# A change to a kernel

A Trainium2 kernel in raw Bass. Each change is traced through the code before it is run; then its result is given, and at the end why.

## The inputs

From the reference program:

~~~python
D_MODEL = 1024
BATCH = 1
SEQ = 256
DEPTH = 2
CHUNK = 64
NORM_EPS = 1e-6
A_HEAD_DIM = 64
A_WIDTH = D_MODEL // 2
A_HEADS = A_WIDTH // A_HEAD_DIM
A_DECAY_LORA = 64
A_ICLR_LORA = 64
A_VRES_LORA = 32
A_GATE_LORA = 128
A_GN_EPS = 64e-5
B_HEAD_DIM = 128
B_WIDTH = D_MODEL // 2
B_HEADS = B_WIDTH // B_HEAD_DIM
B_CONV = 4
EVEN_IN = 3 * A_WIDTH + 4 * B_WIDTH + 2 * B_HEADS
MIX_WIDTH = A_WIDTH + B_WIDTH
C_HEAD_DIM = 64
C_HEADS = D_MODEL // C_HEAD_DIM
C_WIDTH = C_HEADS * C_HEAD_DIM
C_WINDOW_CHUNKS = 8
C_MAX_REL = 256
D_FF = 4 * D_MODEL
PLE_DIM = 256
N_EVEN = (DEPTH + 1) // 2
N_ODD = DEPTH // 2
GRID_W = 64
CTX_LEN = 256
HEAD_DIM = 64
Q_BLOCK = 128
ROPE_THETA = 10000.0
EPS = 1e-6
MIX_HALF = D_MODEL // 2
NA_HEADS = MIX_HALF // HEAD_DIM
NA_WIN_R = 8
NA_WIN_C = 16
DA_VDIM = 2 * HEAD_DIM
DA_HEADS = MIX_HALF // DA_VDIM
GQA_Q_HEADS = MIX_HALF // HEAD_DIM
GQA_KV_HEADS = GQA_Q_HEADS // 4
HY_WIDTH = MIX_HALF
HY_EMB_DIM = 33
HY_FILTER_ORDER = 64
def setup_inputs(seed=0):
    out = dict(first_inputs(seed))
    for name, value in second_inputs(seed + 1).items():
        if name != "x":
            out[name + "_2"] = value
    return out
def setup_inputs(seed=0):
    import zlib
    import numpy as np
    out = dict(_drawn_inputs(seed))
    spreads = {}
    factors = {'rwkv_w1': 5.432,
     'rwkv_w2': 5.354,
     'rwkv_k_k': 3.618,
     'rwkv_ln_g': 2.963,
     'rwkv_ln_b': 6.437,
     'gdn_norm_g': 2.847,
     'attn_q_g': 8.0,
     'attn_k_g': 8.0,
     'ffn_conv_b_2': 8.0,
     'na_q_gain_2': 8.0,
     'na_k_gain_2': 8.0,
     'na_rpb_2': 200.0,
     'da_q_gain_2': 8.0,
     'da_k_gain_2': 8.0,
     'da_lambda_q1_2': 8.0,
     'da_lambda_k1_2': 6.979,
     'da_lambda_q2_2': 8.0,
     'da_lambda_k2_2': 8.0,
     'da_subln_gain_2': 6.721,
     'gqa_q_gain_2': 8.0,
     'gqa_k_gain_2': 8.0,
     'hy_conv_b_2': 5.446,
     'hy_freq_2': 8.0}
    for name, (base, spread) in spreads.items():
        noise = np.random.default_rng([zlib.crc32(name.encode()), seed]).standard_normal(out[name].shape)
        drawn = base * np.exp(spread * noise) if base else spread * noise
        out[name] = jnp.asarray(drawn.astype(out[name].dtype))
    for name, factor in factors.items():
        out[name] = (out[name] * factor).astype(out[name].dtype)
    return out
~~~

## The kernel

This version passes the check below. Parts that the changes do not touch are left out, as marked.

~~~python
from contextlib import ExitStack
import math
import numpy as np
import concourse.bass as bass
from concourse import mybir
ACT = mybir.ActivationFunctionType
ALU = mybir.AluOpType
AX = mybir.AxisListType
F32 = mybir.dt.float32
P = 128
D = 1024
KT = D // P
# ... lines 13 to 57 left out
def neighbour_table(rpb):
    c = np.arange(64)
    start = np.clip(c - 8, 0, 48)[:, None]
    inside = (c[None, :] >= start) & (c[None, :] < start + 16)
    off = np.clip(c[None, :] - c[:, None] + 15, 0, 30)
    rows = np.arange(4)
    t = rpb[:, (rows[None, :] - rows[:, None] + 7)[:, None, :, None], off[None, :, None, :]]
    t = np.where(inside[None, None, :, None, :], t, NEG).reshape(8, 2, P, SEQ)
    return np.ascontiguousarray(t.transpose(2, 1, 0, 3).reshape(P, -1), np.float32)
def hyena_constants():
    n = SEQ
    t = np.linspace(0.0, 1.0, n, dtype=np.float32)[:, None]
    w = 2.0 * math.pi * np.arange(n, dtype=np.float32)[:, None] / n
    f = np.linspace(1e-4, 15, 16, dtype=np.float32)[None, :]
    z = np.concatenate([t, np.cos(f * w), -np.sin(f * w)], -1)
    zt = np.zeros((P, n))
    zt[:33] = z.T
    deltas = np.linspace(math.log(1e-2) / 1.5, math.log(1e-2) / 0.3, 512, dtype=np.float32)
    decay = np.exp(-t * np.abs(deltas))
    back = decay.copy()
    back[0] = 0.0
    dec = np.concatenate([decay.reshape(2, P, 512), back.reshape(2, P, 512)], 0).transpose(1, 0, 2).reshape(P, -1)
    tt = np.arange(n)[:, None].astype(np.float64)
    ff = np.arange(n + 1)[None, :].astype(np.float64)
    ang = 2 * np.pi * tt * ff / (2 * n)
    fre, fim = np.cos(ang), -np.sin(ang)
    fwd = np.zeros((P, 2, 2 * n + P))
    turn = fim[:, :P].copy()
    turn[:, 0] = fre[:, n]
    fwd[:, :, :n] = fre[:, :n].reshape(2, P, n).transpose(1, 0, 2)
    fwd[:, :, n:2 * n] = fim[:, :n].reshape(2, P, n).transpose(1, 0, 2)
    fwd[:, :, 2 * n:] = turn.reshape(2, P, P).transpose(1, 0, 2)
    cf = np.full((n, 1), 2.0)
    cf[0] = 1.0
    ire = cf * fre[:, :n].T / (2 * n)
    iim = cf * fim[:, :n].T / (2 * n)
    iim[0] = fre[:, n] / (2 * n)
    inv = np.concatenate([ire.reshape(2, P, n), iim.reshape(2, P, n)], 0).transpose(1, 0, 2)
    return (np.ascontiguousarray(np.concatenate([zt, dec], 1), np.float32),
# ... lines 97 to 105 stand in the diff
                + [(f"pproj{i}", 2048)] + [(f"pgate{i}.{h}", 4096) for h in range(2)])
    def ffn(i):
        return ([(f"cup{i}.{n}", 4096) for n in range(11)]
                + [(f"cdown{i}.{s}.{h}.{n}", 4096 if n < 2 else 3072) for s in range(2 - i) for n in range(3) for h in range(2)])
    plan += mlp(0) + [(f"qkv{i}", 4096) for i in range(6)] + [(f"aout{i}", 4096) for i in range(2)] + mlp(1)
    plan += [(f"win{i}", 4096) for i in (3, 4, 0, 1, 2, 5)] + [(f"wout{i}", 4096) for i in range(2)] + ffn(0)
    plan += [("hin1", 4096), ("hfilter", 3 * 64 + 1024), ("hin2", 4096), ("gq", 4096), ("gkv", 8 * 256), ("hin0", 4096)]
    plan += [(f"oout{i}", 4096) for i in range(2)] + ffn(1)
    return plan
COLS = {}
def column_plan():
    at, out = 0, {}
    for name, n in (("mix0", 8), ("mix1", 8), ("ffn0", 8), ("ffn1", 8), ("mu_proj", 12), ("mu_keep", 12), ("mu_lora", 24),
                    ("w0", 4), ("a0", 4), ("k_k", 4), ("k_a", 4), ("r_k", 4), ("conv", 48), ("attn_q", 1), ("attn_k", 1),
                    ("c", 16), ("fconv_w0", 66), ("fconv_b0", 22), ("fconv_w1", 66), ("fconv_b1", 22),
                    ("na_q", 1), ("na_k", 1), ("da_q", 1), ("da_k", 1), ("lam", 4), ("subln", 1), ("gqa_q", 1), ("gqa_k", 1),
                    ("hconv_w", 36), ("hconv_b", 12), ("hb", 3), ("hfreq", 1), ("hskip", 4), ("bada0", 48), ("bada1", 48)):
        out[name] = (at, n)
        at += n
    return out, at
ROWS = (("ln_g", 512), ("ln_b", 512), ("gdn_g", 128), ("a_log", 4), ("dt", 4), ("ple0", 1024), ("ple1", 1024))
def row_plan():
    at, out = 0, {}
    for name, n in ROWS:
        out[name] = (at, n)
        at += n
    return out, at
LOADS = ("x0", "x1", "ident", "colp", "const", "start", "mix_rows", "ctx", "ple0", "rel", "ple1", "even", "bias", "odd", "rows", "gates")
CPLAN, NCOL = column_plan()
RPLAN, NROW = row_plan()
CONST = shape_constants()
KPLAN = {}
_at = 0
for _k, _v in CONST.items():
    KPLAN[_k] = (_at, _v.shape[1])
    _at += _v.shape[1]
NCONST = _at
class Steps:
    def __init__(self, eng, done, marks, by=1):
# ... lines 145 to 149 left out
    def wait_ge(self, sem, n):
        key = str(sem)
        if n > self.seen.get(key, 0):
            self.eng.wait_ge(sem, n)
            self.seen[key] = n
    def mark(self, *names):
        for name in names:
            self.marks[name] = (self.done, self.n)
def build(nc, T, out, counts):
    with ExitStack() as ctx:
# ... lines 160 to 184 left out
        SCW = sb("SCW", [P, KT, 54])[:, :, :]
# ... lines 186 to 217 left out
        def at(name):
            if name not in marks:
                unknown.add(name)
                return 0
            return marks[name][1]
# ... lines 223 to 250 left out
        def pe_feature_block(wname, label, tok=SEQ, kt=KT, tiles=4, act_of=None, m0=0, col=None, after=None):
# ... lines 252 to 255 left out
            for m in range(tiles):
# ... lines 257 to 264 left out
                elif m % per == per - 1:
# ... lines 266 to 269 left out
        def pe_token_blocks(wnames, kts, label, lhs, tiles=2):
# ... lines 271 to 273 left out
            for wname, kt in zip(wnames, kts):
                w = weight(wname)[:, 0:kt * 512].rearrange("p (k c) -> p k c", k=kt)
                for t in range(tiles):
# ... lines 277 to 282 left out
                    elif k0 + kt == total:
# ... lines 284 to 365 left out
        def dve_left_sums(label, n, a, S, bufs=2):
# ... lines 367 to 433 left out
        def pe_seven_rows(label, names, groups, S, T, act_of, n, seq=None, between={}):
# ... lines 435 to 477 left out
        def dve_row_sums(label, q, names, cols, S, which, prev=None):
# ... lines 479 to 608 left out
        def pe_head_norm(label, sq, n, which="head_ones"):
# ... lines 610 to 875 left out
        def pe_ada(j, b=None):
            q = j % 12
            ps = open_bank(f"ada{j}", b)
            w = weight(f"ada{j // 12}.{q}").rearrange("p (k c) -> p k c", k=KT)
            for k in range(KT):
                r = 32 * (k % 4)
                last = mm(ps[r:r + 32, :], SCW[:, k, 22 - 2 * q:54 - 2 * q], w[:, k, :], k < 4, k >= 4)
            weight_used(last, f"ada{j // 12}.{q}")
            pe.mark(f"ada{j}")
        def dve_ada(j):
            ps = full(dve, f"ada{j}")
            if j % 12 == 0:
                if j:
                    dve.wait_ge(tensor_done, at(f"mod{j // 12 - 1}"))
                nc.vector.tensor_copy(ADR, ps[:, :]).then_inc(vector_done, dve.one())
            else:
                dve.wait_ge(vector_done, dve.n)
                tt(ADR, ADR, ps[:, :], ALU.add).then_inc(vector_done, dve.one())
            dve.mark(f"read ada{j}", f"ada row{j}")
        def pe_mod(i):
            pe.wait_ge(vector_done, at(f"ada row{12 * i + 11}"))
            ps = open_bank(f"mod{i}")
            for m in range(4):
                last = mm(ps[:, 32 * m:32 * m + 32], ADR[:, m * P:(m + 1) * P], K("ada_sum"), True, True)
            last.then_inc(tensor_done, pe.one())
            pe.mark(f"mod{i}")
        def dve_mod(i):
            ps = full(dve, f"mod{i}")
            src = ps[:, 0:P].rearrange("p (m c) -> p m c", m=4)[:, :, 0:24].rearrange("p m (j s) -> p j m s", s=2)
            bias = C(f"bada{i}", 0, 48).rearrange("p (j m) -> p j m", m=4).unsqueeze(3).broadcast_to([P, 12, 4, 2])
            tt(MOD[:, i].rearrange("p (j m) s -> p j m s", m=4), src, bias, ALU.add).then_inc(vector_done, dve.one())
            dve.wait_ge(vector_done, dve.n)
            dve.mark(f"read mod{i}")
            for m in (1, 4):
                c = MOD[:, i, 8 * m:8 * m + 8, :]
                ts(c, c, 1.0, None, ALU.add).then_inc(vector_done, dve.one())
            dve.wait_ge(vector_done, dve.n)
            dve.mark(f"mod{i} ready")
        def pe_lora_up():
            pe.wait_ge(scalar_done, at("lora hid"))
            w = weight("lora_out")[:, 0:1536].rearrange("p (k c) -> p k c", k=3)
# ... lines 917 to 929 left out
            pe.mark("slot of lora_out")
# ... lines 931 to 959 left out
        def pe_bgate(t):
            if t == 0:
                state["block"] = weight("bgate").rearrange("p (k c) -> p k c", k=KT)
# ... lines 963 to 965 left out
            if t:
                weight_used(last, "bgate")
# ... lines 968 to 970 left out
        def pe_bab():
            w = weight("bab")[:, 0:64].rearrange("p (k c) -> p k c", k=KT)
# ... lines 973 to 976 left out
            weight_used(last, "bab")
# ... lines 978 to 1058 left out
        def pe_bchunk_in(c):
            t, r = c // 2, slice(64 * (c % 2), 64 * (c % 2) + 64)
            pe.wait_ge(vector_done, at(f"bstate{c - 1}"))
            ps = open_bank(f"vn{c}")
            for h in range(4):
                last = mm(ps[r, h * P:(h + 1) * P], WT[:, t * 4 + h, r], SB_[:, h, :], True, True)
            last.then_inc(tensor_done, pe.one())
            pe.mark(f"vn{c}")
            state["ob"] = open_bank(f"ob{c}")
            for h in range(4):
                mm(state["ob"][r, h * P:(h + 1) * P], QD[:, t * 4 + h, r], SB_[:, h, :], h == 0, False)
        def pe_bchunk_out(c):
            t, r = c // 2, slice(64 * (c % 2), 64 * (c % 2) + 64)
            pe.wait_ge(vector_done, at(f"vn out{c}"))
            if c < 3:
                ps = open_bank(f"dsb{c}")
                for h in range(4):
                    last = mm(ps[:, h * P:(h + 1) * P], KD[r, t * 4 + h, :], VNb[r, h * P:(h + 1) * P], True, True)
                last.then_inc(tensor_done, pe.one())
                pe.mark(f"dsb{c}")
            ps = state["ob"] if c > 0 else open_bank(f"ob{c}")
            for h in range(4):
                last = mm(ps[r, h * P:(h + 1) * P], QK[r, t * 4 + h, :], VNb[r, h * P:(h + 1) * P], c == 0, True)
            last.then_inc(tensor_done, pe.one())
            pe.mark(f"ob{c}")
        def pe_mix():
            pe_feature_block("rkv1", "raw k")
            w = weight("lora_in")[:, 0:2048].rearrange("p (k c) -> p k c", k=KT)
            pe.wait_ge(vector_done, at("lora mixed1"))
            ps = open_bank("lora")
            for k in range(KT):
                for i in range(2):
                    r = slice(64 * i, 64 * i + 64)
                    last = mm(ps[r, 0:SEQ], w[:, k, r], MIXED[i][:, k, :], k == 0, k == KT - 1)
            last.then_inc(tensor_done, pe.one())
            pe.mark("lora wa")
            pe.wait_ge(vector_done, at("lora mixed2"))
            for k in range(KT):
                last = mm(ps[:, SEQ:512], w[:, k, P:SEQ], MIXED[2][:, k, :], k == 0, k == KT - 1)
# ... lines 1098 to 1103 stand in the diff
            def spread_keys():
                pe.wait_ge(vector_done, at("kk inv"))
                ps = [open_bank(f"kk wide{g}") for g in range(4)]
                for g in range(4):
                    r = slice(32 * g, 32 * g + 32)
# ... lines 1109 to 1116 stand in the diff
                for t in range(2):
                    pe_turn(f"{n}{t}", [src[:, g, t * P:(t + 1) * P] for g in range(4)])
# ... lines 1119 to 1126 stand in the diff
                pe.wait_ge(scalar_done, at("vt out"))
                for t in range(2):
                    ps = open_bank(f"lv{t}")
                    for hd in range(8):
                        for r in HALF:
                            last = mm(ps[r, hd * 64:hd * 64 + 64], LAK[r, slot8(t, hd), :], VT[r, t, hd * 64:hd * 64 + 64], True, True)
                    last.then_inc(tensor_done, pe.one())
                    pe.mark(f"lv{t}")
            def bonus():
                pe.wait_ge(vector_done, at("rkr"))
                ps = open_bank("bonus")
                for t in range(2):
                    for g in range(4):
                        last = mm(ps[:, t * 8 + 2 * g:t * 8 + 2 * g + 2], TMP[:, g, t * P:(t + 1) * P], K("head_pick32")[:, 0:2], True, True)
                last.then_inc(tensor_done, pe.one())
                pe.mark("bonus")
            for k in range(1, 6):
# ... lines 1144 to 1149 stand in the diff
                    elif k == 2:
                        own_values()
                    else:
                        bonus()
                        pe_bab()
                elif k == 4:
# ... lines 1156 to 1176 stand in the diff
                ps = open_bank(f"u{t}")
                for hd in range(8):
                    for r in HALF:
                        last = mm(ps[r, hd * 64:hd * 64 + 64], XT1[r, slot8(t, hd), :], LVT[r, t, hd * 64:hd * 64 + 64], True, True)
                last.then_inc(tensor_done, pe.one())
                pe.mark(f"u{t}")
            ps = [open_bank(f"apt{i}") for i in range(2)]
            for t in range(2):
                for g in range(4):
                    for h, i in ((0, 0), (1, 1), (1, 0), (0, 1)):
                        hd, to = 2 * g + h, slice((4 * t + g) * CH, (4 * t + g + 1) * CH)
                        last = mm(ps[i][HALF[h], to], AT_[HALF[i], t, hd * 64:hd * 64 + 64], XT1[HALF[i], slot8(t, hd), :], True, True)
            last.then_inc(tensor_done, pe.one())
# ... lines 1190 to 1212 stand in the diff
                for h in range(4):
                    for r in HALF:
                        last = mm(ps[r, h * P:(h + 1) * P], XT2[r, t * 4 + h, :], CVV[r, (4 * t + h) * P:(4 * t + h + 1) * P], True, True)
                last.then_inc(tensor_done, pe.one())
                pe.mark(f"ub{t}")
            ps = [open_bank(f"wb{i}") for i in range(2)]
            for n in range(8):
                for i, r in enumerate(HALF):
                    last = mm(ps[i][:, n * CH:(n + 1) * CH], KBP[r, n, :], XT2[r, n, :], True, True)
            last.then_inc(tensor_done, pe.one())
            pe.mark("wb0", "wb1")
# ... lines 1224 to 1233 stand in the diff
                m = 2 * h + j
                activation(dst[:, m, :], ps[:, j * SEQ:(j + 1) * SEQ], ACT.Identity, scale=C("mu_keep", 4 * i + m)).then_inc(scalar_done, act.one())
            act.mark(f"kept {n}.{h}")
        def act_bq(j):
            ps = full(act, f"bq.{j}")
            for i in range(2):
                m = 2 * j + i
                activation(cv(m), ps[:, i * SEQ:(i + 1) * SEQ], ACT.Identity, scale=C("conv", 36 + m)).then_inc(scalar_done, act.one())
            act.mark(f"bq kept{j}")
        def act_mix():
            for h in range(2):
                act_keep("k", 1, KF, h)
            ps = full(act, "lora")
            activation(LH[64:P, 0, :], ps[64:P, 0:SEQ], ACT.Copy).then_inc(scalar_done, act.one())
            activation(LH[0:64, 0, :], ps[0:64, 0:SEQ], ACT.Tanh).then_inc(scalar_done, act.one())
            activation(LH[:, 1, :], ps[:, SEQ:512], ACT.Sigmoid).then_inc(scalar_done, act.one())
            act.mark("read lora", "lora hid")
            act.wait_ge(vector_done, at("vn"))
            activation(SQK, VN1, ACT.Square).then_inc(scalar_done, act.one())
            act.mark("kk sq")
            act_keep("r", 0, R, 0)
            for h in range(2):
                ps = full(act, f"lora up0.{h}")
                for j in range(2):
                    m = 2 * h + j
                    activation(TMP[:, m, :], ps[:, j * SEQ:(j + 1) * SEQ], ACT.Sigmoid, bias=C("w0", m)).then_inc(scalar_done, act.one())
                act.mark(f"read lora up0.{h}")
            act.mark("lora sig0")
            for h in range(2):
                ps = full(act, f"lora up1.{h}")
                for j in range(2):
                    m = 2 * h + j
                    activation(AV[:, m, :], ps[:, j * SEQ:(j + 1) * SEQ], ACT.Sigmoid, bias=C("a0", m)).then_inc(scalar_done, act.one())
                act.mark(f"read lora up1.{h}")
            act.mark("lora sig1")
            for t in range(2):
                copy_out(act, f"gate a{t}", GA[:, t, :])
            ps = full(act, "kk ss")
            activation(INVK, ps[:, 0:SEQ], ACT.Sqrt, bias=K("eps")).then_inc(scalar_done, act.one())
# ... lines 1273 to 1291 left out
            for k in range(1, 6):
# ... lines 1293 to 1314 left out
                if k == 4:
# ... lines 1316 to 1321 left out
                    act.mark("v silu")
# ... lines 1323 to 1437 left out
            dve.wait_ge(vector_done, dve.n)
            tt(YA, YA, GA, ALU.mult).then_inc(vector_done, dve.one())
            dve.mark("ya src")
        def dve_bchunk_in(c):
            t, r = c // 2, slice(64 * (c % 2), 64 * (c % 2) + 64)
            if c == 0:
                nc.vector.tensor_copy(VNb[r, :], UB[r, t, :]).then_inc(vector_done, dve.one())
            else:
                ps = full(dve, f"vn{c}")
                tt(VNb[r, :], UB[r, t, :], ps[r, :], ALU.subtract).then_inc(vector_done, dve.one())
                dve.mark(f"read vn{c}")
            dve.mark(f"vn out{c}")
        def dve_bchunk_out(c):
            t, rb = c // 2, 64 * (c % 2)
            r = slice(rb, rb + 64)
            if c < 3:
                ps = full(dve, f"dsb{c}")
                dve.wait_ge(vector_done, dve.n)
                if c == 0:
                    nc.vector.tensor_copy(SB_, k4(ps[:, :])).then_inc(vector_done, dve.one())
                else:
                    for h in range(4):
                        stt(SB_[:, h, :], SB_[:, h, :], EG[:, 4 * t + h, rb + 63:rb + 64], ps[:, h * P:(h + 1) * P],
                            ALU.mult, ALU.add).then_inc(vector_done, dve.one())
                dve.mark(f"read dsb{c}", f"bstate{c}")
            copy_out(dve, f"ob{c}", YB[r, t, :], lambda ps: ps[r, :])
        def dve_mix():
            dve.wait_ge(vector_done, dve.n)
            tt(SHIFT[:, :, 1:SEQ], HT[:, :, 0:SEQ - 1], HT[:, :, 1:SEQ], ALU.subtract).then_inc(vector_done, dve.one())
            ts(SHIFT[:, :, 0:1], HT[:, :, 0:1], -1.0, None, ALU.mult).then_inc(vector_done, dve.one())
            dve.wait_ge(vector_done, dve.n)
            for i in range(3):
                for k in range(KT):
                    stt(MIXED[i][:, k, :], SHIFT[:, k, :], C("mu_lora", 8 * i + k), HT[:, k, 0:SEQ], ALU.mult, ALU.add).then_inc(vector_done, dve.one())
                dve.mark(f"lora mixed{i}")
            for h in range(2):
                dve_mixed("k", 1, KF, h)
            dve.wait_ge(vector_done, dve.n)
# ... lines 1476 to 1481 stand in the diff
            for g in range(4):
                nc.vector.tensor_tensor_scan(WI[:, g, :], K("carry"), TMP[:, g, :], 0.0, ALU.mult, ALU.add).then_inc(vector_done, dve.one())
            dve.wait_ge(vector_done, dve.n)
            tt(KK, WI, TMP, ALU.subtract).then_inc(vector_done, dve.one())
            dve.wait_ge(vector_done, dve.n)
            dve.mark("cw")
            dve.wait_ge(scalar_done, at("kk root"))
            nc.vector.reciprocal(INVK, INVK).then_inc(vector_done, dve.one())
            dve.mark("kk inv")
            dve.wait_ge(scalar_done, at("lora sig1"))
            for g in range(4):
                ts(TMP[:, g, :], AV[:, g, :], 1.0, C("k_a", g), ALU.subtract, ALU.mult).then_inc(vector_done, dve.one())
            dve.wait_ge(vector_done, dve.n)
            stt(KF, TMP, 1.0, KF, ALU.add, ALU.mult).then_inc(vector_done, dve.one())
            dve_mixed("r", 0, R, 1)
            for g in range(4):
                ps = full(dve, f"kk wide{g}")
                tt(VN1[:, g, :], VN1[:, g, :], ps[:, 0:SEQ], ALU.mult).then_inc(vector_done, dve.one())
                dve.mark(f"read kk wide{g}")
            dve.wait_ge(scalar_done, at("decays"))
            dve.wait_ge(vector_done, dve.n)
            stt(KK, KK, -1.0, VN1, ALU.mult, ALU.mult).then_inc(vector_done, dve.one())
            tt(AV, AV, VN1, ALU.mult).then_inc(vector_done, dve.one())
            dve.wait_ge(vector_done, dve.n)
            for g in range(4):
                stt(TMP[:, g, :], R[:, g, :], C("r_k", g), KF[:, g, :], ALU.mult, ALU.mult).then_inc(vector_done, dve.one())
            tt(AV, AV, WN, ALU.mult).then_inc(vector_done, dve.one())
            dve.wait_ge(vector_done, dve.n)
# ... lines 1510 to 1525 stand in the diff
                    dve_conv(2 * k - 2)
                if k < 5:
# ... lines 1528 to 1533 stand in the diff
                        dve.mark("lak ready")
                elif k == 4:
                    dve.wait_ge(scalar_done, at("ab out"))
                    dve.wait_ge(loaded["start"], at("rows 1c"))
                    tt(b3(ZZ), b3(ZZ), rows(DTr, 2), ALU.add).then_inc(vector_done, dve.one())
                    dve.wait_ge(vector_done, dve.n)
                    stt(ZN, ZZ, -1.0, ZZ, ALU.mult, ALU.min).then_inc(vector_done, dve.one())
                    dve.mark("z")
                else:
                    dve.wait_ge(scalar_done, at("softplus"))
                    stt(ZZ, ZZ, 0.0, ZN, ALU.max, ALU.add).then_inc(vector_done, dve.one())
                    dve.wait_ge(vector_done, dve.n)
                    stt(b3(GTt), b3(ZZ), -1.0, rows(ALr, 2), ALU.mult, ALU.mult).then_inc(vector_done, dve.one())
                    dve.wait_ge(vector_done, dve.n)
                    nc.vector.tensor_copy(GW, bc(GTt, [P, 8, P])).then_inc(vector_done, dve.one())
# ... lines 1549 to 1559 stand in the diff
                if k < 3:
                    dve_mask(*(("mrb", MRB, "own_upto"), ("mrk", MRK, "own_upto"))[k - 1])
                if k == 4:
                    dve.wait_ge(scalar_done, at("bqk root"))
# ... lines 1564 to 1572 stand in the diff
                    stt(cv(o + c), cv(o + c), gain, ps[:, a:a + SEQ], ALU.mult, ALU.mult).then_inc(vector_done, dve.one())
# ... lines 1574 to 1581 stand in the diff
            for i in range(2):
                copy_out(dve, f"apt{i}", APT.rearrange("p g (t i c) -> p i t g c", t=2, i=2)[:, i],
                         lambda ps: ps[:, :].rearrange("p (t g c) -> p t g c", t=2, g=4))
            dve.wait_ge(vector_done, dve.n)
            dve_chunk_in(0)
            copy_out(dve, "gc", GC, lambda ps: ps[:, 0:8])
            dve.wait_ge(vector_done, dve.n)
            for t in range(2):
                ps = k4(full(dve, f"gcb{t}")[:, :])
                for r in HALF:
                    tt(DT[r, 4 * t:4 * t + 4, :], ps[r, :, r], bc(GC[r, 4 * t:4 * t + 4], [CH, 4, CH]), ALU.subtract).then_inc(vector_done, dve.one())
            dve.wait_ge(vector_done, dve.n)
            ts(DT, DT, 0.0, None, ALU.min).then_inc(vector_done, dve.one())
            dve.mark("gcb in")
            dve.wait_ge(scalar_done, at("decay"))
            stt(LT2, own(full(dve, "kkb"), 8), -1.0, DT, ALU.mult, ALU.mult).then_inc(vector_done, dve.one())
            dve.mark("read kkb")
            dve.wait_ge(vector_done, dve.n)
            tt(LT2, LT2, BB, ALU.mult).then_inc(vector_done, dve.one())
            dve.wait_ge(vector_done, dve.n)
            dve_inverse_first("gdn", 0, LT2, XT2, XI2)
# ... lines 1603 to 1611 stand in the diff
            k8, v8 = KTQ.rearrange("p k (a c) -> p k a c", a=2), CVV.rearrange("p (a c) -> p a c", a=8)
            def wide(ap):
                return ap.rearrange("p (k a) -> p k a", a=2).unsqueeze(3).broadcast_to([P, 4, 2, P])
            def k42(ap):
                return ap.rearrange("p (k a) c -> p k a c", a=2)
            for k in range(1, 6):
                if k < 5:
                    dve_masked("gdn", k + 1, 0, MASKED2, LT2)
                if k < 4:
# ... lines 1621 to 1627 stand in the diff
                else:
# ... lines 1629 to 1639 stand in the diff
                    tt(v8, v8, bc(BETA, [P, 8, P]), ALU.mult).then_inc(vector_done, dve.one())
                    tt(k42(KBP), k8, wide(BEG), ALU.mult).then_inc(vector_done, dve.one())
                elif k == 3:
                    tt(k42(KD), k8, wide(KDS), ALU.mult).then_inc(vector_done, dve.one())
                    for t in range(2):
                        tt(QD[:, 4 * t:4 * t + 4, :], CVQK[:, 0:4, t * P:(t + 1) * P], EG[:, 4 * t:4 * t + 4, :], ALU.mult).then_inc(vector_done, dve.one())
                elif k == 4:
                    dve_y_centre()
                    dve_y_var()
            for t in range(2):
                copy_out(dve, f"ub{t}", UB[:, t, :])
            for i, r in enumerate(HALF):
                copy_out(dve, f"wb{i}", WT[:, :, r], lambda ps: own(ps, 8))
            dve.wait_ge(vector_done, dve.n)
            for c in range(4):
                dve_bchunk_in(c)
                if c == 1:
# ... lines 1657 to 1666 stand in the diff
            y = YB.rearrange("p t (h c) -> p (t h) c", h=4)
            tt(SQ8, y, y, ALU.mult).then_inc(vector_done, dve.one())
            dve.wait_ge(vector_done, dve.n)
            nc.vector.tensor_reduce(INV2, SQ8, AX.X, ALU.add).then_inc(vector_done, dve.one())
            dve.mark("ob sq")
            dve.wait_ge(scalar_done, at("ob root"))
            nc.vector.reciprocal(INV2, INV2).then_inc(vector_done, dve.one())
            dve.wait_ge(vector_done, dve.n)
            tt(y, y, bc(INV2, [P, 8, P]), ALU.mult).then_inc(vector_done, dve.one())
            dve.wait_ge(vector_done, dve.n)
            tt(y, y, rows(NG, 8), ALU.mult).then_inc(vector_done, dve.one())
            dve.wait_ge(vector_done, dve.n)
            tt(YB, YB, GB, ALU.mult).then_inc(vector_done, dve.one())
            dve.mark("yb src")
            dve_mod(1)
        def pe_norm_sum(label, tiles):
            pe.wait_ge(scalar_done, at(label + " sq"))
            ps = open_bank(f"{label} ss")
            for q, a, src in tiles:
                last = mm(ps[32 * q:32 * q + 32, a:a + src.shape[-1]], K("head_pick32"), src, True, True)
            last.then_inc(tensor_done, pe.one())
            pe.mark(f"{label} ss")
        def act_norm_root(label, inv):
            ps = full(act, f"{label} ss")
            activation(inv, ps[:, :], ACT.Sqrt, bias=K("eps"), scale=1.0 / 64).then_inc(scalar_done, act.one())
            act.mark(f"read {label} ss", f"{label} root")
        def dve_norm_inverse(label, inv):
            dve.wait_ge(scalar_done, at(f"{label} root"))
            nc.vector.reciprocal(inv, inv).then_inc(vector_done, dve.one())
            dve.mark(f"{label} inv")
        def pe_norm_spread(label, inv):
            pe.wait_ge(vector_done, at(f"{label} inv"))
            ps = [open_bank(f"{label} wide{c}") for c in range(4)]
            for c in range(4):
                r = slice(32 * c, 32 * c + 32)
                last = mm(ps[c][:, :], K("head_sel")[r, :], inv[r, :], True, True)
            last.then_inc(tensor_done, pe.one())
            pe.mark(*[f"{label} wide{c}" for c in range(4)])
        def dve_norm_apply(label, places):
# ... lines 1706 to 1723 left out
                dve.mark(f"read rot {label}{b // 2}")
            tt(Q, Q, rows(rc[:, 0, :], n), ALU.mult).then_inc(vector_done, dve.one())
            dve.wait_ge(vector_done, dve.n)
            tt(Q, Q, tmp[:, 0:n, :], ALU.add).then_inc(vector_done, dve.one())
            dve.mark(f"{label} rotated")
        def keep_and_square(label, dst, sq, view=None):
            ps = full(act, label)
            s = ps[:, :] if view is None else view(ps)
            activation(dst, s, ACT.Copy).then_inc(scalar_done, act.one())
            activation(sq, s, ACT.Square).then_inc(scalar_done, act.one())
            act.mark("read " + label)
        def dve_add(label, h, tiles, gate=None):
            for t in tiles:
                ps = full(dve, f"{label}{h}.{t}")
                dst = X[:, t, h * 512:(h + 1) * 512]
                if gate is None:
                    tt(dst, dst, ps[:, :], ALU.add).then_inc(vector_done, dve.one())
                else:
                    tt(junk512, ps[:, :], gate(t)[:, h * 512:(h + 1) * 512], ALU.mult).then_inc(vector_done, dve.one())
                    dve.wait_ge(vector_done, dve.n)
                    tt(dst, dst, junk512, ALU.add).then_inc(vector_done, dve.one())
                    dve.wait_ge(vector_done, dve.n)
                dve.mark(f"read {label}{h}.{t}")
        def pe_start():
            pe.wait_ge(vector_done, at("fill zero"))
            pe_fill(12, ADR[:, 0:P])
            pe.wait_ge(loaded["ident"], at("ident in"))
            for t in range(2):
                pe_turn_tile("mix0", t, XN1)
                if t == 0:
                    pe_fill(3, ADR[:, 0:P])
            pe.wait_ge(vector_done, at("mix0 ready 1"))
        def act_start():
            act.wait_ge(vector_done, at("ada zero"))
            activation(SM[:, 254:255], SCW[:, 0, 0:1], ACT.Sqrt).then_inc(scalar_done, act.one())
            for t in range(2):
                act.wait_ge(loaded[f"x{t}"], at(f"x{t} in"))
                act.wait_ge(loaded["ident"], at("ident in"))
# ... lines 1762 to 1767 stand in the diff
            dve.mark("fill zero")
            nc.vector.memset(SCW, 0.0).then_inc(vector_done, dve.one())
            dve.mark("ada zero", "mix0 x0", "mix0 x1")
            for t in range(2):
                dve_unit("mix0", t, four(XN1[:, t, :]))
            dve.wait_ge(loaded["colp"], at("colp in"))
            for t in range(2):
                dve_turned("mix0", t, lambda t: C("mix0", 0, 8))
            for n in ("attn_q", "na_q", "da_q", "gqa_q"):
                ts(C(n), C(n), 0.125, None, ALU.mult).then_inc(vector_done, dve.one())
            ts(C("mu_keep", 0, 12), C("mu_keep", 0, 12), -1.0, 1.0, ALU.mult, ALU.add).then_inc(vector_done, dve.one())
            dve.mark("kept ready")
            ts(C("subln"), C("subln"), 1.0 - (0.8 - 0.6), None, ALU.mult).then_inc(vector_done, dve.one())
        def act_eout():
            for h in range(2):
                if h == 1:
                    act.wait_ge(vector_done, at("ob sq"))
                    activation(INV2, INV2, ACT.Sqrt, bias=K("eps"), scale=1.0 / P).then_inc(scalar_done, act.one())
                    act.mark("ob root")
                for t in range(2):
                    n = f"ymix turned {t}.{h}"
                    ps = full(act, n)
                    activation(HT[:, 4 * h:4 * h + 4, t * P:(t + 1) * P], k4(ps[:, :]), ACT.Copy).then_inc(scalar_done, act.one())
                    act.mark("read " + n)
            act_gate_rows()
        def dve_eout():
            pass
        def pe_eout():
            ws, pss = [], {}
            for h, (Y, src) in enumerate(((YA, "ya src"), (YB, "yb src"))):
                pe.wait_ge(vector_done, at(src))
                for t in range(2):
                    pe_turn(f"ymix turned {t}.{h}", [Y[:, t, i * P:(i + 1) * P] for i in range(4)])
                if h == 0:
                    pe_mod(1)
                for t in range(2):
                    pe.wait_ge(scalar_done, at(f"read ymix turned {t}.{h}"))
                for t in range(2):
# ... lines 1806 to 2259 left out
        def act_ffn(i, S):
# ... lines 2261 to 2267 left out
            def silu(m, j):
# ... lines 2269 to 2277 left out
            for m in range(2):
                silu(m, m)
            todo, last = [], 1
            joined = None
            for p in range(5):
                l = f"cup{i} {p}"
                for q in range(len(cup_groups[i])):
# ... lines 2285 to 2287 left out
                    for x in todo[:len(todo) // 2]:
                        silu(*x)
                    act_seven_copy(l, q, 5, CM5)
                    for x in todo[len(todo) // 2:]:
                        silu(*x)
# ... lines 2293 to 2299 left out
            for x in todo:
                silu(*x)
# ... lines 2302 to 3089 left out
def lay_out(a):
# ... lines 3091 to 3097 left out
    def cols(prefix, w, at=0):
# ... lines 3099 to 3103 left out
    put("bgate", w[:, 3072:3584])
    put("bab", w[:, 3584:3592])
    put("lora_in", np.concatenate([f["rwkv_w1"][0], f["rwkv_a1"][0], f["rwkv_g1"][0]], 1))
    up = np.zeros((P, 1536), np.float32)
    up[:64, 0:512], up[64:, 512:1024], up[:, 1024:] = f["rwkv_w2"][0], f["rwkv_a2"][0], f["rwkv_g2"][0]
    blocks["lora_out"] = up
    cols("eout", f["even_w_out"][0])
    for i in range(2):
# ... lines 3112 to 3117 left out
        cols(f"ada{i}.", f["w_ada_2"][i])
# ... lines 3119 to 3139 left out
    plan = weight_plan()
    W = np.zeros((len(plan), P, SLOT), np.float32)
    for i, (name, n) in enumerate(plan):
# ... lines 3143 to 3167 left out
    for name, (at, n) in CPLAN.items():
# ... lines 3169 to 3194 left out
~~~

## The check

Each version is built for the chip and then run in the instruction-level simulator with its race detector on. The run must end, and the outputs must be finite and agree with the reference within bounds. A version can fail by a data race, a semaphore race, a deadlock, NaN or inf, wrong values, a read of memory that it has not written, or a refusal by the build. The simulator fills memory that was never written with NaN and refuses most reads of bytes that still belong to an earlier tile.

## Change 1, to the kernel above

~~~diff
--- before.py
+++ after.py
@@ -97,9 +97,9 @@
             np.ascontiguousarray(np.concatenate([fwd.reshape(P, -1), inv.reshape(P, -1)], 1), np.float32))
 def weight_plan():
     plan = []
-    plan += [("rkv1", 4096), ("lora_in", 8 * 256), ("rkv0", 4096), ("lora_out", 3 * 512), ("rkv2", 4096)]
     ada = [(f"ada{j // 12}.{j % 12}", 4096) for j in range(24)]
-    plan += ada[0:3] + [("bqkv0", 4096), ada[3], ("bqkv1", 4096), ada[4], ("bqkv2", 4096), ("bab", 64), ("bgate", 4096)] + ada[5:]
+    plan += [("rkv1", 4096), ("lora_in", 8 * 256), ada[0], ("rkv0", 4096), ("lora_out", 3 * 512), ("rkv2", 4096)]
+    plan += ada[1:4] + [("bqkv0", 4096), ada[4], ("bqkv1", 4096), ada[5], ada[6], ("bqkv2", 4096), ada[7], ("bab", 64), ("bgate", 4096)] + ada[8:]
     plan += [(f"eout{i}", 4096) for i in range(2)]
     def mlp(i):
         return ([(f"up{i}.{n}", 4096) for n in range(8)] + [(f"down{i}.{h}.{n}", 4096) for n in range(4) for h in range(2)]
@@ -1098,6 +1098,8 @@
             last.then_inc(tensor_done, pe.one())
             pe.mark("lora", "slot of lora_in")
             pe.wait_ge(loaded["const"], at("const in"))
+            pe.wait_ge(scalar_done, at("c silu"))
+            pe_ada(0)
             pe_half_block("rkv0", "raw r", 0, 0)
             pe_lora_up()
             pe_half_block("rkv0", "raw r", 1, 0)
@@ -1109,8 +1111,9 @@
                     last = mm(ps[g][:, 0:SEQ], K("head_sel")[r, :], INVK[r, :], True, True)
                 last.then_inc(tensor_done, pe.one())
                 pe.mark(*[f"kk wide{g}" for g in range(4)])
+                pe_ada(1)
             pe_feature_block("rkv2", "raw v", after={0: spread_keys})
-            pe_ada(0)
+            pe_ada(2)
             pe.wait_ge(vector_done, at("tilde"))
             pe_scores("lt", AV, KK)
             for n, src in (("at", KK), ("bt", AV), ("kt", KF)):
@@ -1119,8 +1122,7 @@
             pe.wait_ge(vector_done, at("v mixed"))
             for t in range(2):
                 pe_turn(f"vt{t}", [VF[:, g, t * P:(t + 1) * P] for g in range(4)])
-            pe_ada(1)
-            pe_ada(2)
+            pe_ada(3)
             pe_half_block("bqkv0", "bq", 0, 0)
             def own_values():
                 pe.wait_ge(vector_done, at("lak ready"))
@@ -1144,6 +1146,8 @@
                 for g in range(2):
                     pe_lx("rwkv", k, g, MASKED1, XI1)
                 if k < 4:
+                    if k > 1:
+                        pe_ada(2 * k + 1)
                     pe_half_block(f"bqkv{k - 1}", "bq", 1, 4 * (k - 1))
                     if k == 1:
                         pe_scores("lak", KF, KK)
@@ -1156,21 +1160,20 @@
                     pe_bgate(1)
                     pe_bnorm_sum()
                 else:
-                    pe_ada(7)
+                    pe_ada(10)
                     pe_bnorm_spread()
                 for g in range(2):
                     pe_xlx("rwkv", k, g, LX1, XT1)
                 if k < 3:
-                    pe_ada(k + 2)
+                    pe_ada(2 * k + 2)
                     pe_scores(*(("mrb", AV, R), ("mrk", KF, R))[k - 1])
                     pe_half_block(f"bqkv{k}", "bq", 0, 4 * k)
                 elif k == 3:
                     pe_bgate(0)
-                    pe_ada(5)
+                    pe_ada(8)
                 elif k == 4:
-                    pe_ada(6)
-            pe_ada(8)
-            pe_ada(9)
+                    pe_ada(9)
+            pe_ada(11)
             for g in range(2):
                 pe.wait_ge(vector_done, at(f"rwkv 6.{g} X"))
             for t in range(2):
@@ -1190,23 +1193,22 @@
             pe.mark("apt0", "apt1")
             pe_decay()
             pe_bscores()
-            pe_ada(10)
+            pe_mod(0)
+            pe_ada(12)
             pe_chunk_out(0)
-            pe_ada(11)
+            pe_ada(13)
             for k in range(1, 6):
                 pe_lx("gdn", k, 0, MASKED2, XI2)
                 if k < 4:
                     pe_chunk_in(k)
                 else:
-                    pe_ada(2 * k + 7)
+                    pe_ada(2 * k + 9)
                 pe_xlx("gdn", k, 0, LX2, XT2)
-                if k == 1:
-                    pe_mod(0)
                 if k < 4:
                     pe_chunk_out(k)
-                    pe_ada(11 + k)
-                else:
-                    pe_ada(2 * k + 8)
+                    pe_ada(13 + k)
+                elif k == 4:
+                    pe_ada(18)
             pe.wait_ge(vector_done, at("gdn ready"))
             for t in range(2):
                 ps = open_bank(f"ub{t}")
@@ -1224,10 +1226,8 @@
             for c in range(4):
                 if c > 0:
                     pe_bchunk_in(c)
-                pe_ada((19, 20, 22, 23)[c])
+                pe_ada(20 + c)
                 pe_bchunk_out(c)
-                if c == 1:
-                    pe_ada(21)
         def act_keep(n, i, dst, h):
             ps = full(act, f"raw {n}.{h}")
             for j in range(2):
@@ -1476,6 +1476,7 @@
             for g in range(4):
                 ts(VN1[:, g, :], KF[:, g, :], C("k_k", g), None, ALU.mult).then_inc(vector_done, dve.one())
             dve.mark("vn")
+            dve_ada(0)
             dve_mixed("r", 0, R, 0)
             dve.wait_ge(scalar_done, at("lora sig0"))
             dve.wait_ge(loaded["const"], at("const in"))
@@ -1510,16 +1511,16 @@
             tt(KF, KF, WN, ALU.mult).then_inc(vector_done, dve.one())
             tt(R, R, WI, ALU.mult).then_inc(vector_done, dve.one())
             dve.mark("rkr", "tilde")
+            dve_ada(1)
             for h in range(2):
                 dve_mixed("v", 2, VF, h)
             dve.mark("v mixed")
-            dve_ada(0)
+            dve_ada(2)
             dve.wait_ge(scalar_done, at("lt out"))
             for g in range(2):
                 dve_inverse_first("rwkv", g, LT1, XT1, XI1)
                 dve_masked("rwkv", 1, g, MASKED1, LT1)
-            dve_ada(1)
-            dve_ada(2)
+            dve_ada(3)
             dve_conv(0)
             for k in range(1, 6):
                 if 1 < k < 4:
@@ -1528,6 +1529,8 @@
                     for g in range(2):
                         dve_masked("rwkv", k + 1, g, MASKED1, LT1)
                 if k < 4:
+                    if k > 1:
+                        dve_ada(2 * k + 1)
                     dve_conv(2 * k - 1)
                     if k == 1:
                         dve_mask("lak", LAK, "own_before")
@@ -1549,11 +1552,11 @@
                     nc.vector.tensor_copy(BW, bc(BETA, [P, 8, CH])).then_inc(vector_done, dve.one())
                     dve.mark("g wide")
                 if k == 5:
-                    dve_ada(7)
+                    dve_ada(10)
                 for g in range(2):
                     dve_grow("rwkv", k, g, XI1, XT1)
                 if k < 3:
-                    dve_ada(k + 2)
+                    dve_ada(2 * k + 2)
                 if k < 5:
                     for g in range(2):
                         dve_flip("rwkv", k, g, XI1, XT1)
@@ -1564,9 +1567,9 @@
                     nc.vector.reciprocal(INVG, INVG).then_inc(vector_done, dve.one())
                     dve.mark("bqk inv")
                 if k == 3:
-                    dve_ada(5)
+                    dve_ada(8)
                 elif k == 4:
-                    dve_ada(6)
+                    dve_ada(9)
             for c in range(4):
                 ps = full(dve, f"bqk wide{c}")
                 for o, gain, a in ((0, P ** -0.5, 0), (4, 1.0, SEQ)):
@@ -1574,8 +1577,7 @@
                 dve.mark(f"read bqk wide{c}")
             dve.wait_ge(scalar_done, at("v silu"))
             dve.mark("bqk normed")
-            dve_ada(8)
-            dve_ada(9)
+            dve_ada(11)
             dve.wait_ge(scalar_done, at("lv out"))
             for t in range(2):
                 copy_out(dve, f"u{t}", PU[:, t, :])
@@ -1603,9 +1605,10 @@
             tt(QK, own(full(dve, "qkb"), 8), DT, ALU.mult).then_inc(vector_done, dve.one())
             dve.mark("read qkb")
             dve_masked("gdn", 1, 0, MASKED2, LT2)
-            dve_ada(10)
+            dve_ada(12)
             dve_chunk_out(0)
-            dve_ada(11)
+            dve_ada(13)
+            dve_mod(0)
             dve.wait_ge(scalar_done, at("gcb exp"))
             tt(BEG, BEG, BETA, ALU.mult).then_inc(vector_done, dve.one())
             nc.vector.tensor_copy(KDS, DT[:, :, CH - 1]).then_inc(vector_done, dve.one())
@@ -1621,7 +1624,7 @@
                     dve.wait_ge(vector_done, dve.n)
                     dve_chunk_in(k)
                 else:
-                    dve_ada(2 * k + 7)
+                    dve_ada(2 * k + 9)
                 dve_grow("gdn", k, 0, XI2, XT2)
                 if k < 5:
                     dve_flip("gdn", k, 0, XI2, XT2)
@@ -1629,11 +1632,10 @@
                     dve.mark("gdn ready")
                 if k < 4:
                     dve_chunk_out(k)
-                    dve_ada(11 + k)
-                else:
-                    dve_ada(2 * k + 8)
+                    dve_ada(13 + k)
+                elif k == 4:
+                    dve_ada(18)
                 if k == 1:
-                    dve_mod(0)
                     tt(QK, QK, rows(K("own_upto"), 8), ALU.mult).then_inc(vector_done, dve.one())
                 elif k == 2:
                     dve.wait_ge(scalar_done, at("kv out"))
@@ -1657,10 +1659,8 @@
                     dve_y_affine()
                 if c == 2:
                     dve_y_out()
-                dve_ada((19, 20, 22, 23)[c])
+                dve_ada(20 + c)
                 dve_bchunk_out(c)
-                if c == 1:
-                    dve_ada(21)
                 if c == 0:
                     dve_y_scale()
                 dve.wait_ge(vector_done, dve.n)
@@ -1762,6 +1762,7 @@
                 act_rms("mix0", t, four(JK0[:, t, :]))
             act.wait_ge(loaded["colp"], at("colp in"))
             activation(SCW[:, :, 22:24], C("c", 0, 16).rearrange("p (k s) -> p k s", s=2), ACT.Silu).then_inc(scalar_done, act.one())
+            act.mark("c silu")
             act.wait_ge(vector_done, at("kept ready"))
         def dve_start():
             nc.vector.memset(ADR[:, 0:P], 0.0).then_inc(vector_done, dve.one())
~~~

### Trace

1. Hunks in order.
- `weight_plan`: `ada0` moves between `lora_in` and `rkv0`; then ada1-3, bqkv0, ada4, bqkv1, ada5, ada6, bqkv2, ada7, bab, bgate, ada8 onward. Weight slots.
- `pe_mix` head: a wait on `at("c silu")`, then `pe_ada(0)`. One PSUM bank, `tensor_done`.
- `spread_keys`: `pe_ada(1)` at its end; `pe_ada(2)` after rkv2; `pe_ada(3)` before bqkv0.
- PE rwkv loop: new `pe_ada(2*k+1)` for k=2,3; the others renumbered; `pe_ada(11)` after it.
- PE gdn part: `pe_mod(0)` moves ahead of ada12; ada13-19; then `pe_ada(20 + c)`.
- DVE: matching moves; `dve_ada(0)` after `vn`, `dve_ada(1)` after `tilde`, `dve_mod(0)` after ada13. Buffers ADR and MOD.
- `act_start`: new mark `c silu` on `scalar_done`.

2. Does PE consume weights in plan order? PE first uses: rkv1, lora_in, ada0, rkv0, lora_out, rkv2, ada1 (inside rkv2's `after`), ada2, ada3, bqkv0. k=1: bqkv0 second half, ada4, bqkv1. k=2: ada5, bqkv1 second half, ada6, bqkv2. k=3: ada7, bqkv2 second half, bab, bgate, ada8. k=4: ada9. k=5: ada10. Then ada11, ada12, ada13; gdn k=1..3 give 14, 15, 16; k=4 gives 17 and 18; k=5 gives 19; c=0..3 give 20..23. This is the plan exactly, each of the 24 once. The plan holds the same number of entries, so `W` keeps its shape.

3. Can a slot be freed out of order and stall the loader? rkv2 is now held over ada1, bqkv1 over ada5, bqkv2 over ada7. A held block delays the load that reuses its slot; the block needed in between is the next plan entry, so two slots are enough. The slot code is left out; nothing printed makes a cycle.

4. Does the DVE order match? After `vn`: 0. After `tilde`: 1. After `v mixed`: 2, then 3. k=1: 4. k=2: 5, 6. k=3: 7, 8. k=4: 9. k=5: 10. Then 11, 12, 13, mod0, 14, 15, 16, 17, 18, 19, 20..23. Each matches a `full(dve, f"ada{j}")` on a label that PE marks, in ascending order.

5. Who writes `SCW` before `pe_ada(0)`? DVE runs `nc.vector.memset(SCW, 0.0)` and marks `ada zero`; ACT waits for it, writes `SCW[:, :, 22:24]` with Silu and increments `scalar_done`. The new `act.mark("c silu")` records the count after that increment, before any further ACT step. With q=0 the operand is columns 22 to 53, of which 22 and 23 are Silu and the rest zeros. PE's `pe.wait_ge(scalar_done, at("c silu"))` orders the write, and through ACT the memset. All later ada blocks follow on PE.

6. Is ADR safe at the earlier `dve_ada(0)`? Its columns 0:128 hold the zeros that `pe_fill(12, ADR[:, 0:P])` and `pe_fill(3, ...)` read. DVE copies into ADR only after `full(dve, "ada0")`. The Trainium skill's TensorE page states that matmuls start and complete in program order, so the printed fills are finished by then. The memset is ordered as well: `dve_mix` opens with `dve.wait_ge(vector_done, dve.n)`. Whether a left-out line reads or aliases ADR cannot be seen.

7. Does the head deadlock? PE reaches ada0 after `lora mixed2`, which DVE marks before `vn`. DVE then waits for ada0, which needs only its weight, a free bank and ACT's Silu from `act_start`. ACT's `kk sq` waits for `vn`, already marked ahead of `dve_ada(0)`. No cycle.

8. ada1 sits behind four `kk wide` banks. DVE reads these in order, reaches `tilde` and then ada1; PE runs on to raw v.1 and ada2 before it waits for `tilde`. Before DVE passes `tilde` PE must have issued only `spread_keys` and earlier work. Could opening ada1 or raw v.1 need a bank that DVE frees only after ada1? `open_bank` is left out. In a ring of eight, the labels before ada1 are the kk wides, raw v.0, raw r.1, kk ss and a gate; the gate and kk ss are read by ACT before `kk inv` can happen, and raw r.1 by DVE before the kk wides. PE needs raw v.0's bank only after ada2, and DVE reads it following ada1. The order runs forward.

9. In the loop, k=2: PE does ada5 and then bqkv1's second half; DVE does `dve_conv(2)`, masks, ada5, `dve_conv(3)`. k=3 is alike with ada7 and `dve_conv(5)`. Reader order follows writer order.

10. `dve_ada(j)` for j not 0 or 12 carries `dve.wait_ge(vector_done, dve.n)`, so a moved call can take a wait away; VectorE's page says its DRAIN does not make a same-engine read-after-write safe. The pairs 1, 2 and 8, 9 became 3 and 11: one wait remains, covering all before it. The call after `dve_bchunk_out(1)` went, but the loop's own `dve.wait_ge(vector_done, dve.n)` follows. At gdn k=5 the last ada went; next is `copy_out(dve, "ub0", ...)`, whose matmuls come after PE's wait on `gdn ready`.

11. ada12 replaces ada10 and has no such wait. Its neighbours are `dve_masked("gdn", 1, ...)`, which concerns LT2, and `dve_chunk_out(0)`. Does chunk_out(0) need a fresh DVE result? `dve_chunk_in(0)` ran far earlier with several full waits after it, ahead of the `gcb` work. The body is left out; the QK and LT2 writes just before belong to the other mixer. ada13 then waits for everything. No printed dependence is exposed.

12. ADR at the change of group: `pe_mod(0)` waits for `ada row11`, which DVE marks in `dve_ada(11)` before `u{t}`; all twelve rows are summed. `dve_ada(12)` overwrites ADR only after `at("mod0")`, and `full` on ada12 already implies it since PE issues mod0 first. ada13 adds after its wait. pe_mod(1) still comes in `pe_eout` after ada23.

13. Bank of mod0: PE opens mod0, ada12, chunk_out(0)'s banks, ada13; DVE reads ada12, chunk_out(0), ada13, mod0. PE needs nothing from the mod0 read to reach ada13 unless more than about seven banks open between, and chunk_out's share is hidden but also stood between mod0 and its reader before.

14. What went with the moved `dve_mod(0)` at k=1? Its closing wait stood before `tt(QK, QK, rows(K("own_upto"), 8), ...)`. QK was last written ahead of ada13's full wait, and ada14's wait comes directly before as well. On PE, the old mod0 wait on row 11 also covered chunk_out(0); `pe_chunk_in(1)` ran ahead of that old wait, so it cannot have depended on it.

15. Weighing: order of weights, producers and readers agrees, and each lost wait is covered by a printed one except around `dve_chunk_out(0)`, whose operands look old. The riskiest new access is `pe_ada(0)`'s read of SCW, closed by the wait on `c silu`; next is the ADR overwrite by ada12, closed by `dve.wait_ge(tensor_done, at(f"mod{j // 12 - 1}"))`. The forecast is a pass, with residual risk in hidden bank and chunk code.

Verdict before the run: it passes the check (chance of passing: 85 in 100).

### Result

The version passed the check. It also gave the right result on a Trainium2 chip.

## Why change 1 passed

A near version failed with a data race:

~~~text
RaceCondition: Single-core race (core 0)
READ(SCW) without proper synchronization with prior op WRITE(SCW) which is Activation instruction #6, but this READ is only synchronized with Activation instructions through #5.
Prior Instruction I-7366 : ACT Activation wait:S[loaded_colp]>=16 out=[dt.float32@SCW_set+22:[[432, 128], [54, 8], [1, 2]]] in=[dt.float32@CP_set+150:[[505, 128], [1, 16]], 0, 1, 0] func=ActivationFunctionType.Silu  update:S[scalar_done]++1
[cut]
~~~

From that version to this one:

~~~diff
--- before.py
+++ after.py
@@ -1099,4 +1099,5 @@
             pe.mark("lora", "slot of lora_in")
             pe.wait_ge(loaded["const"], at("const in"))
+            pe.wait_ge(scalar_done, at("c silu"))
             pe_ada(0)
             pe_half_block("rkv0", "raw r", 0, 0)
@@ -1193,4 +1194,5 @@
             pe_decay()
             pe_bscores()
+            pe_mod(0)
             pe_ada(12)
             pe_chunk_out(0)
@@ -1203,6 +1205,4 @@
                     pe_ada(2 * k + 9)
                 pe_xlx("gdn", k, 0, LX2, XT2)
-                if k == 1:
-                    pe_mod(0)
                 if k < 4:
                     pe_chunk_out(k)
@@ -1609,4 +1609,5 @@
             dve_chunk_out(0)
             dve_ada(13)
+            dve_mod(0)
             dve.wait_ge(scalar_done, at("gcb exp"))
             tt(BEG, BEG, BETA, ALU.mult).then_inc(vector_done, dve.one())
@@ -1636,5 +1637,4 @@
                     dve_ada(18)
                 if k == 1:
-                    dve_mod(0)
                     tt(QK, QK, rows(K("own_upto"), 8), ALU.mult).then_inc(vector_done, dve.one())
                 elif k == 2:
@@ -1763,4 +1763,5 @@
             act.wait_ge(loaded["colp"], at("colp in"))
             activation(SCW[:, :, 22:24], C("c", 0, 16).rearrange("p (k s) -> p k s", s=2), ACT.Silu).then_inc(scalar_done, act.one())
+            act.mark("c silu")
             act.wait_ge(vector_done, at("kept ready"))
         def dve_start():
~~~

The easiest place to break is the first stationary read of `SCW` in `pe_ada(0)`. For q=0 it takes columns 22 to 53, and ACT writes columns 22 and 23 with the Silu in `act_start`. Before the change, `pe_ada(0)` came after `pe_lora_up`, whose `pe.wait_ge(scalar_done, at("lora hid"))` waits for a later ACT count and so covered the Silu as well. The change issues `pe_ada(0)` ahead of `pe_lora_up`, and that cover is lost.

The new `act.mark("c silu")` records the count straight after the Silu's increment, and `pe.wait_ge(scalar_done, at("c silu"))` makes PE wait for it. The memset of `SCW` is ordered through the same wait, because ACT waited for `ada zero` first.

The near version lacks both lines. Its message names the write, I-7366, ACT instruction #6, a Silu into `SCW_set+22` that increments `scalar_done`, and says that the read is synchronized only through #5. The reading instruction is cut; it is likely the `mm` of `pe_ada(0)`.

The deciding rule is on the Trainium skill's architecture page: engines run in parallel and synchronize only through semaphores. The message applies it to this pair.

The trace in hindsight. The forecast was right. Step 5 decided it, with the lines that the near version's race confirms.

Step 7 is false in "which needs only its weight, a free bank and ACT's Silu": `pe.wait_ge(loaded["const"], at("const in"))` also stands before `pe_ada(0)`. No cycle follows from it.

Step 14 tests the moved wait on `ada row11` against `pe_chunk_in(1)` alone; `pe_chunk_out(1)` came after the old wait and was left unchecked.

Steps 3, 8, 11 and 13 rested on left-out slot, bank and chunk code. The pass settles their doubts, and the one about `pe_chunk_out(1)`, for the simulator's check. The chip run shows a right result there, not an order on every schedule.

To carry over. When a matmul block is moved ahead of other work on PE, check which earlier wait covered each operand that another engine writes; if that wait now comes later, a wait that covers the write, such as one on the writer's own mark, must precede the moved read.
